# A change to a kernel

A Trainium2 kernel in raw Bass. Each change is traced through the code before it is run; then its result is given, and at the end why.

## The inputs

From the reference program:

~~~python
D_MODEL = 1024
BATCH = 1
SEQ = 512
DEPTH = 2
N_MIXERS = 2
D_FF = 2816
EPS = 1e-6
A_HEADS = 4
A_DK = 128
A_DV = 256
A_QK = A_HEADS * A_DK
A_V = A_HEADS * A_DV
A_CONV = 4
A_CHUNK = 64
A_PROJ = 2 * A_QK + 2 * A_V + 2 * A_HEADS
B_HEADS = 4
B_DH = 128
B_DV = 2 * B_DH
B_QK = B_HEADS * 2 * B_DH
B_V = B_HEADS * B_DV
B_PROJ = 2 * B_QK + B_V
ROPE_THETA = 500000.0
ROPE_DIM = B_DH // 4
Q_BLOCK = 128
N_A = (DEPTH + 1) // 2
N_B = DEPTH // 2
kernel_name = "hybrid_mlstm_diffattn_macaron_adaln"
_drawn_inputs = setup_inputs
def setup_inputs(seed: int = 0) -> dict:
    key = jax.random.key(seed)
    ks = jax.random.split(key, 24)
    f32 = jnp.float32
    def nrm(k, shape, scale):
        return jax.random.normal(k, shape, f32) * scale
    x = nrm(ks[0], (BATCH, SEQ, D_MODEL), 1.0)
    c = nrm(ks[1], (BATCH, D_MODEL), 1.0)
    offs = jax.random.randint(ks[2], (BATCH, 1), 0, 1024, dtype=jnp.int32)
    positions = (offs + jnp.arange(SEQ, dtype=jnp.int32)[None, :]).astype(jnp.int32)
    ada_w = nrm(ks[3], (DEPTH, D_MODEL, 9 * D_MODEL), 0.3 * D_MODEL ** -0.5)
    ada_base = jnp.zeros((DEPTH, 3, 3, D_MODEL), f32).at[:, :, 2, :].set(1.0)
    ada_b = (ada_base + nrm(ks[4], (DEPTH, 3, 3, D_MODEL), 0.02)).reshape(DEPTH, 9 * D_MODEL)
    norm_g = 1.0 + nrm(ks[5], (DEPTH, 3, D_MODEL), 0.02)
    ffn_w13 = nrm(ks[6], (DEPTH, 2, D_MODEL, 2 * D_FF), D_MODEL ** -0.5)
    ffn_w2 = nrm(ks[7], (DEPTH, 2, D_FF, D_MODEL), D_FF ** -0.5)
    a_w_in = nrm(ks[8], (N_A, D_MODEL, A_PROJ), D_MODEL ** -0.5)
    a_conv_w = nrm(ks[9], (N_A, A_CONV, 2 * A_QK), A_CONV ** -0.5)
    a_conv_b = nrm(ks[10], (N_A, 2 * A_QK), 0.02)
    i_bias = nrm(ks[11], (N_A, A_HEADS), 0.1)
    f_bias = jnp.linspace(3.0, 6.0, A_HEADS, dtype=f32)[None, :] + nrm(ks[12], (N_A, A_HEADS), 0.1)
    a_b_if = jnp.concatenate([i_bias, f_bias], axis=-1)
    a_norm_g = 1.0 + nrm(ks[13], (N_A, A_V), 0.02)
    a_w_out = nrm(ks[14], (N_A, A_V, D_MODEL), A_V ** -0.5)
    b_w_in = nrm(ks[15], (N_B, D_MODEL, B_PROJ), D_MODEL ** -0.5)
    b_lam = nrm(ks[16], (N_B, 4, B_DH), 0.1)
    b_norm_g = 1.0 + nrm(ks[17], (N_B, B_DV), 0.02)
    b_w_out = nrm(ks[18], (N_B, B_V, D_MODEL), B_V ** -0.5)
    final_g = 1.0 + nrm(ks[19], (D_MODEL,), 0.02)
    return {"x": x, "c": c, "positions": positions, "ada_w": ada_w, "ada_b": ada_b,
            "norm_g": norm_g, "ffn_w13": ffn_w13, "ffn_w2": ffn_w2,
            "a_w_in": a_w_in, "a_conv_w": a_conv_w, "a_conv_b": a_conv_b, "a_b_if": a_b_if,
            "a_norm_g": a_norm_g, "a_w_out": a_w_out,
            "b_w_in": b_w_in, "b_lam": b_lam, "b_norm_g": b_norm_g, "b_w_out": b_w_out,
            "final_g": final_g}
def setup_inputs(seed=0):
    import zlib
    import numpy as np
    out = dict(_drawn_inputs(seed))
    spreads = {}
    factors = {'a_conv_b': 8.0, 'a_norm_g': 12.773, 'b_norm_g': 23.937, 'final_g': 7.907}
    for name, (base, spread) in spreads.items():
        noise = np.random.default_rng([zlib.crc32(name.encode()), seed]).standard_normal(out[name].shape)
        drawn = base * np.exp(spread * noise) if base else spread * noise
        out[name] = __import__('jax').numpy.asarray(drawn.astype(out[name].dtype))
    for name, factor in factors.items():
        out[name] = (out[name] * factor).astype(out[name].dtype)
    return out
~~~

## The kernel

This version passes the check below. Parts that the changes do not touch are left out, as marked.

~~~python
import math
from contextlib import ExitStack
import numpy as np
import concourse.bass as bass
from concourse import mybir
F32 = mybir.dt.float32
F32R = mybir.dt.float32r
I32 = mybir.dt.int32
ALU = mybir.AluOpType
ACT = mybir.ActivationFunctionType
AX = mybir.AxisListType
P = 128
D = 1024
S = 512
FF = 2816
KT = D // P
FT = FF // P
ST = S // P
HEADS = 4
DK = 128
DV = 256
# ... lines 22 to 30 left out
SLOTS = 4
# ... lines 32 to 34 left out
N13 = 2 * FT
# ... lines 36 to 42 left out
U_F2 = U_F1 + UNITS_FFN
U_B = U_F2 + UNITS_FFN
# ... lines 45 to 56 stand in the diff
N_FFN = (0, 2, 3, 5)
SQUARES = (KT + 1, KT + 4, KT + 1, KT + 1, KT + 4, KT + 1)
SQ_BASE = tuple(sum(SQUARES[:r]) for r in range(SUBS))
# ... lines 60 to 62 left out
Q_A_OUT = 32
Q_B_OUT = 88
# ... lines 65 to 80 left out
        scale = 2.0 ** (10 - math.floor(math.log2(rest)))
# ... lines 82 to 85 left out
def build_trunk(nc, xT, cols, gate_bias, rope_rows, positions, ada, w13, w2, wa, wb, out):
    ctx = ExitStack()
    with ctx:
        def sem(name):
            return ctx.enter_context(nc.semaphore(name))
# ... lines 91 to 93 left out
        def place(name, shape, dt=F32):
            offset = top[0]
            top[0] += (int(np.prod(shape[1:])) * 4 + 31) // 32 * 32
            return at(name, shape, dt, offset)
# ... lines 98 to 103 left out
        buf = [place(f"buf{i}", [P, S]) for i in range(2)]
# ... lines 105 to 119 left out
        ones = place("ones", [P, P])
        ident = place("ident", [P, P])
        mask_st = place("mask_st", [P, P])
        mask_ts = place("mask_ts", [P, P])
        select = place("select", [HEADS, HEADS, P])
# ... lines 125 to 130 stand in the diff
        lam_mul = place("lam_mul", [P, 2])
        lam_exp = place("lam_exp", [P, 2])
# ... lines 133 to 150 left out
        a_qk, a_v, a_o, a_h, neg_m, exp_m = carve(
            [("a_qk", [P, 8, S]), ("a_v", [P, ST, 1024]), ("a_o", [P, 8, S]), ("a_h", [P, 8, S]),
             ("neg_m", [P, HEADS, S]), ("exp_m", [P, HEADS, S])], region, region_end)
        rows = at("rows", [HEADS, 8, S], F32, region + 3 * 16384)
        WT_OFF = (0, 512, 896, 1152)
        a_wt = carve([("a_wt0", [P, 1280]), ("a_wt1", [P, 1280])], ada_region, region)
        b_qk, b_v, b_o, b_at0, b_at1, b_cos, b_sin, b_rot, b_tmp = carve(
            [("b_qk", [P, 16, S]), ("b_v", [P, ST, 1024]), ("b_o", [P, 8, S]),
             ("b_at0", [P, ST, S]), ("b_at1", [P, ST, S]),
             ("b_cos", [ROPE_DIM, S]), ("b_sin", [ROPE_DIM, S]), ("b_rot", [ROPE_DIM, S]),
             ("b_tmp", [ROPE_DIM, S])], region, region_end)
# ... lines 162 to 164 left out
        acc = ctx.enter_context(nc.psum_tensor("acc", [P, 4, S], F32))
        outp = ctx.enter_context(nc.psum_tensor("outp", [P, 2, S], F32))
        stat = ctx.enter_context(nc.psum_tensor("stat", [P, S], F32))
        aux = ctx.enter_context(nc.psum_tensor("aux", [P, S], F32))
# ... lines 169 to 171 left out
        unit_done = sem("unit_done")
        half_done = sem("half_done")
        acc_free = [sem(f"acc_free{i}") for i in range(4)]
        out_free = [sem(f"out_free{i}") for i in range(2)]
# ... lines 176 to 183 left out
        src_ready = sem("src_ready")
# ... lines 185 to 205 left out
        a_qk_ready = sem("a_qk_ready")
        f_arg_ready = sem("f_arg_ready")
        f_log_ready = sem("f_log_ready")
        m_rows_ready = sem("m_rows_ready")
        em_row_ready = sem("em_row_ready")
        u_turned = sem("u_turned")
        u_col_ready = sem("u_col_ready")
        spread_done = sem("spread_done")
        diag_ready = sem("diag_ready")
        decay_ready = sem("decay_ready")
# ... lines 216 to 223 stand in the diff
        s_done = sem("s_done")
# ... lines 225 to 229 left out
        b_sq_ready = sem("b_sq_ready")
        b_ss_done = sem("b_ss_done")
        stored = sem("stored")
# ... lines 233 to 240 stand in the diff
            return aux[:, 0:H2] if half == 0 else stat[:, H2:S]
# ... lines 242 to 351 left out
        def _(pe):
            def three(bank, a_hi, a_lo, b_hi, b_lo, start, stop):
                pe.matmul(bank, a_hi, b_hi, start=start, stop=False)
                pe.matmul(bank, a_hi, b_lo, start=False, stop=False)
# ... lines 356 to 364 stand in the diff
                    last = three(bank, *block_of(base % SLOTS, k), h_hi[:, k, :], h_lo[:, k, :],
                                 k == 0, k == KT - 1)
                last.then_inc(unit_done, 1)
            def first_group(U, T, n):
                for half in range(2):
                    t = tok(half)
                    for pair in range(2):
                        for k in range(KT):
                            if pair == 0:
                                pe.wait_ge(act_lo_ready, Q_IN[n] + 8 * half + k + 1)
# ... lines 375 to 381 stand in the diff
                                    last.then_inc(unit_done, 1)
                            if half == 0 and pair == 1 and k == KT // 2 - 1:
# ... lines 384 to 402 stand in the diff
                        s = u % SLOTS
# ... lines 404 to 410 stand in the diff
                                last = three(acc[:, tt, :], h_hi[:, k, t0:t0 + P], h_lo[:, k, t0:t0 + P],
                                             w_hi[s][:, kk * 512:kk * 512 + 512],
                                             w_lo[s][:, kk * 512:kk * 512 + 512],
                                             k == 0, k == KT - 1)
                        last.then_inc(unit_done, 1)
            def colsum(sums, n):
                for t in range(KT):
                    last = pe.matmul(aux[:, t:t + 1], sums[:, t * P:(t + 1) * P], ones[:, 0:1],
                                     start=True, stop=True)
                last.then_inc(colsum_done, 1)
            def norm_sum(n, half):
# ... lines 422 to 424 left out
                for j in (2 * half, 2 * half + 1):
                    t = slice(j * P, (j + 1) * P)
                    if r >= 0:
                        last = pe.matmul(stat[:, j:j + 1], sumsq[:, t], ones[:, 0:1], start=True, stop=True)
                        continue
                    for k in range(KT):
                        pe.wait_ge(sq_done, k + 1)
                        last = pe.matmul(stat[:, j:j + 1], x_sq[:, k, t], ones[:, 0:1],
# ... lines 433 to 438 left out
            def ffn(p, ada_first, ada_steps):
                U, T, W = U_FFN[p], T_FFN[p], U_FFN[p] + N13
# ... lines 441 to 447 stand in the diff
                            pe.wait_ge(ada_ready, ada_first + i - 1 + more)
# ... lines 449 to 490 left out
                out_tile(KT - 1, 0, tok(1), KT // 2, between=norm_first_half)
# ... lines 492 to 504 stand in the diff
                                         h_hi[:, k, t], h_lo[:, k, t], k == 0, k == KT - 1)
                        last.then_inc(unit_done if half else half_done, 1)
                        if half and s == 4:
                            norm_sum(n, 0)
                        if half and s == 5:
                            spread_rstd(n, 0)
            def mixer_a():
# ... lines 512 to 543 stand in the diff
                    pe.wait_ge(out_free[0], O_A[0] + h + 1)
                    pe.wait_ge(out_free[1], O_A[1] + h + 1)
# ... lines 546 to 552 stand in the diff
                            c0 = h * DV + d * P
# ... lines 554 to 570 stand in the diff
            def mixer_b():
# ... lines 572 to 585 stand in the diff
                def turn(n):
                    h, i = divmod(n, ST)
                    pe.wait_ge(p_ready, n + 1)
                    pe.wait_ge(out_free[n % 2], O_B[n % 2] + n // 2 + 1)
                    for j in range(i + 1):
                        last = pe.transpose(outp[:, n % 2, j * P:(j + 1) * P],
                                            b_p[n % 2][:, 0, j * P:(j + 1) * P], ident[:, :])
                    last.then_inc(turned, 1)
                def mix(h):
                    for j in range(2):
                        pe.wait_ge(out_free[j], O_B[j] + 1 + 2 * h + 2)
                    if h:
                        pe.wait_ge(b_o_ready, h)
                    for d, bank in enumerate((stat, aux)):
                        c0 = h * DV + d * P
                        for j in range(ST):
                            last = pe.matmul(bank[:, j * P:S], b_v[:, j, c0:c0 + P],
                                             b_at[h % 2][:, j, j * P:S], start=j == 0, stop=j == ST - 1)
                    last.then_inc(pv_done, 1)
                pe.wait_ge(rope_done, 16)
                for n in range(4 * HEADS + 2):
                    if n < 4 * HEADS:
                        scores(n)
                    if 1 <= n <= 4 * HEADS:
# ... lines 610 to 617 stand in the diff
            pe.wait_ge(lam_mul_ready, 1)
            pe.matmul(aux[:, 16:18], ones[:, :], lam_mul[:, :], start=True, stop=True).then_inc(lam_sum_done, 1)
# ... lines 620 to 633 left out
        def _(act):
            def high_part(base, more=0, n=1024):
                act.wait_ge(raw_loaded[base % RAWS], 16 * (base // RAWS + 1) + (16 // RAWS) * more)
                if base >= SLOTS:
                    act.wait_ge(unit_done, base + more - SLOTS + 1)
                act.activation(w_hi[base % SLOTS][:, 0:n], raw[base % RAWS][:, 0:n], ACT.Copy)\
                   .then_inc(hi_ready, 1)
# ... lines 641 to 672 left out
            def ffn(p):
                U, T, r = U_FFN[p], T_FFN[p], N_FFN[p]
                def step(i, more):
                    for j in range(2):
                        u, f = U + 4 * i + 2 * j, 2 * i + j
                        F = FT * p + f
                        act.wait_ge(unit_done, u + 1 + 4 * more)
                        if F >= 2:
                            act.wait_ge(g_lo_ready, F - 1 + 2 * more)
# ... lines 682 to 688 stand in the diff
                        high_part(u + 5, 4 * more)
# ... lines 690 to 701 left out
                def last_tile(half):
                    bank = 1 - half
# ... lines 704 to 711 left out
            def out_projection(U, T, r):
# ... lines 713 to 723 stand in the diff
            def mixer_a():
# ... lines 725 to 731 stand in the diff
                act.activation(rows[:, 5, :], rows[:, 3, :], ACT.Exp).then_inc(act_step, 1)
                act.wait_ge(act_step, 1)
                act.activation(rows[:, 6, :], rows[:, 5, :], ACT.Ln, bias=1.0).then_inc(f_log_ready, 1)
# ... lines 735 to 752 stand in the diff
                        u = u_col[:, 4 * j + h:4 * j + h + 1]
                        o = WT_OFF[j]
                        ins = act.activation(a_wt[h % 2][:, o:o + P], buf[h % 2][:, j * P:(j + 1) * P],
                                             ACT.Exp, bias=u)
                        if j < ST - 1:
# ... lines 758 to 771 stand in the diff
                    act.activation(squares[:, 2 * h:2 * h + 2, :], h_src[:, 2 * h:2 * h + 2, :], ACT.Square)\
                       .then_inc(sq_rdy, 1)
                for h in range(HEADS):
                    act.wait_ge(ss_done, h + 1)
                    act.activation(std[:, h, :], acc[:, h, :], ACT.Sqrt, bias=eps[:, 0:1], scale=1.0 / DV)\
                       .then_inc(acc_free[h], 1)
# ... lines 778 to 785 left out
            def mixer_b():
                U, T = U_B, T_B
                for t in range(16):
                    high_part(U + t + 4)
                    act.wait_ge(unit_done, U + t + 1)
                    act.activation(b_qk[:, t, :], acc[:, t % 4, :], ACT.Copy,
                                   scale=DK ** -0.5 if t < 8 else 1.0)\
# ... lines 793 to 798 left out
                def exps(n):
                    h, i = divmod(n, ST)
                    act.wait_ge(max_ready, n + 1)
                    if n >= 2:
# ... lines 803 to 809 stand in the diff
                def keep(n):
                    h, i = divmod(n, ST)
# ... lines 812 to 822 left out
                squares_and_roots(b_o, lambda h: act.wait_ge(b_o_ready, h + 1), b_qk, b_sq_ready, b_ss_done,
# ... lines 824 to 830 stand in the diff
            act.dma_start(rope_row[:, :], rope_rows).then_inc(small_loaded, 16)
# ... lines 832 to 834 left out
            for k in range(KT):
                act.activation(x_sq[:, k, :], x[:, k, :], ACT.Square).then_inc(sq_done, 1)
# ... lines 837 to 851 left out
        def _(dve):
            chain = [0]
            def link(ins):
                chain[0] += 1
                ins.then_inc(dve_step, 1)
                dve.wait_ge(dve_step, chain[0])
            def colv(name, k, n=1):
                return col[:, COLS[name] + k:COLS[name] + k + n]
            def lows(q, bias, make, t=slice(0, S)):
                def low(k):
                    dve.wait_ge(act_hi_ready, q + k + 1)
                    hi = h_hi[:, k, t].bitcast(F32)
                    if bias is None:
                        ins = dve.tensor_tensor(h_lo[:, k, t], buf[k % 2][:, t], hi, ALU.subtract)
# ... lines 866 to 924 left out
            def ada_half(sl, first, more=0):
                for k in range(first, first + 4):
# ... lines 927 to 931 left out
                    else:
                        dve.wait_ge(ada_used, a + 8 * more)
                        ins = dve.scalar_tensor_tensor(out=ada_acc[:, :], in0=ada_raw[k % 2][:, :],
# ... lines 935 to 937 left out
            def ffn(p, ada_first, ada_steps):
                U, T, r = U_FFN[p], T_FFN[p], N_FFN[p]
                def step(i, more, halves, evac):
                    for j in range(2):
# ... lines 942 to 948 stand in the diff
                        if isinstance(more, int):
# ... lines 950 to 960 left out
                done = 1
                if ada_steps > 1:
                    with dve.Fori(0, ada_steps - 1) as i:
                        step(1, i, True, True)
                    done = ada_steps
# ... lines 966 to 990 left out
            def out_projection(U, r):
                prepare_residual(r, 1.0)
                for o in range(4):
                    dve.wait_ge(unit_done, U + o + 1)
                    residual(r, o, o, acc[:, o % 4, :], acc_free[o % 4])
                for o in range(4, KT):
                    dve.wait_ge(half_done, HALVES[r] + o - 4 + 1)
                    residual(r, o, o, acc[:, o % 4, tok(0)], acc_free[o % 4], tok(0))
                def second_half():
                    for o in range(4, KT):
                        dve.wait_ge(unit_done, U + o + 1)
                        residual(r, o + 4, o, acc[:, o % 4, tok(1)], acc_free[o % 4], tok(1))
                return second_half
# ... lines 1004 to 1009 left out
            def mixer_a():
                U, T = U_A, T_A
                for t in range(8):
# ... lines 1013 to 1018 left out
                    for back in range(1, TAPS):
                        ins = dve.scalar_tensor_tensor(out=y[:, back:S], in0=p[:, 0:S - back],
# ... lines 1021 to 1044 left out
                dve.tensor_tensor(R[5], R[1], R[3], ALU.add).then_inc(m_rows_ready, 1)
                v_evac(U + 9, a_v)
# ... lines 1047 to 1053 stand in the diff
                                      neg_m[:, h, :].rearrange("p (j k) -> p j k", k=P),
                                      mask_st[:, :].unsqueeze(1).broadcast_to([P, ST, P]), ALU.add)\
                       .then_inc(diag_ready, 1)
                def weights(h):
                    dve.wait_ge(decay_ready, h + 1)
                    for j in range(ST):
                        dve.wait_ge(st_done, 4 * h + j + 1)
                        w = a_wt[h % 2][:, WT_OFF[j]:WT_OFF[j] + S - j * P]
                        dve.scalar_tensor_tensor(out=w, in0=acc[:, j, 0:S - j * P], scalar=DK ** -0.5, in1=w,
                                                 op0=ALU.mult, op1=ALU.mult)\
# ... lines 1064 to 1070 stand in the diff
                    dve.wait_ge(dve_step, chain[0])
                    dve.tensor_tensor(rstd[:, :], aux[:, :], rstd[:, :], ALU.max).then_inc(den_read, 1)
                    dve.wait_ge(den_read, h + 1)
                    link(dve.reciprocal(sq[:, :], rstd[:, :]))
# ... lines 1075 to 1100 stand in the diff
                C, Sn, A, B = b_cos[:, :], b_sin[:, :], b_rot[:, :], b_tmp[:, :]
# ... lines 1102 to 1113 left out
                dve.tensor_scalar(Sn, A, rope_row[:, 1:2], None, ALU.mult).then_inc(trig_arg, 1)
                link(dve.scalar_tensor_tensor(out=B, in0=A, scalar=-1.0, in1=A, op0=ALU.mult, op1=ALU.min))
                dve.tensor_scalar(C, B, math.pi / 2, None, ALU.add).then_inc(trig_arg, 1)
            def mixer_b():
                U, T = U_B, T_B
                trig_tables()
# ... lines 1120 to 1126 stand in the diff
                    chain[0] += 1
                    link(dve.tensor_tensor(b_rot[:, :], b_rot[:, :], b_sin[:, :], ALU.mult))
                    dve.tensor_tensor(q, b_tmp[:, :], b_rot[:, :], ALU.add).then_inc(rope_done, 1)
# ... lines 1130 to 1133 left out
                        chain[0] += 1
# ... lines 1135 to 1141 stand in the diff
                    link(dve.tensor_reduce(row_max[:, n % 2, :], acc[:, b:b + 2, 0:(i + 1) * P], AX.X, ALU.max))
                    dve.tensor_scalar(neg_max[:, n % 2, :], row_max[:, n % 2, :], -1.0, None, ALU.mult)\
                       .then_inc(max_ready, 1)
                def combine(n):
                    h, i = divmod(n, ST)
# ... lines 1147 to 1153 stand in the diff
                    dve.scalar_tensor_tensor(out=pr[:, 0, 0:N], in0=pr[:, 0, 0:N], scalar=inv[:, 0:1],
                                             in1=pr[:, 1, 0:N], op0=ALU.mult, op1=ALU.add).then_inc(p_ready, 1)
                def keep(h):
                    dve.wait_ge(pv_done, h + 1)
                    dve.tensor_copy(b_o[:, 2 * h, :], stat[:, :]).then_inc(dve_step, 1)
# ... lines 1159 to 1168 left out
                        keep((n - 6) // 4)
# ... lines 1170 to 1176 stand in the diff
                                             op0=ALU.mult, op1=ALU.mult).then_inc(src_ready, 1)
                lows(Q_B_OUT, None, make)
                return out_projection(U + 24, 4)
            for j in range(2):
                dve.memset(outp[:, j, :], 0.0).then_inc(out_free[j], 1)
# ... lines 1182 to 1190 left out
            for sl, sums in enumerate((ada_acc, early_acc)):
                for k in range(KT):
# ... lines 1193 to 1197 left out
                    else:
                        dve.wait_ge(early_used, n)
                        ins = dve.scalar_tensor_tensor(out=sums[:, :], in0=early_ada[:, n, :],
# ... lines 1201 to 1273 left out
~~~

## The check

Each version is built for the chip and then run in the instruction-level simulator with its race detector on. The run must end, and the outputs must be finite and agree with the reference within bounds. A version can fail by a data race, a semaphore race, a deadlock, NaN or inf, wrong values, a read of memory that it has not written, or a refusal by the build. The simulator fills memory that was never written with NaN and refuses most reads of bytes that still belong to an earlier tile.

## Change 1, to the kernel above

~~~diff
--- before.py
+++ after.py
@@ -45,12 +45,17 @@
 U_F3 = U_B + UNITS_B
 U_END = U_F3 + UNITS_FFN
 U_FFN = (U_F0, U_F1, U_F2, U_F3)
-T_A = N13
-T_F1 = T_A + 64
-T_F2 = T_F1 + N13
-T_B = T_F2 + N13
-T_F3 = T_B + 72
-T_FFN = (0, T_F1, T_F2, T_F3)
+def more_uses(before, *uses):
+    return tuple(b + u for b, u in zip(before, uses))
+T_F0 = (0, 0, 0, 0)
+T_A = more_uses(T_F0, *[N13 // 4] * 4)
+T_A_OUT = more_uses(T_A, 10, 10, 10, 10)
+T_F1 = more_uses(T_A_OUT, 3, 3, 3, 3)
+T_F2 = more_uses(T_F1, *[N13 // 4] * 4)
+T_B = more_uses(T_F2, *[N13 // 4] * 4)
+T_B_OUT = more_uses(T_B, 15, 15, 15, 15)
+T_F3 = more_uses(T_B_OUT, 3, 3, 3, 3)
+T_FFN = (T_F0, T_F1, T_F2, T_F3)
 O_FFN = ((0, 0), (9, 8), (14, 12), (27, 24))
 O_A = (5, 4)
 O_B = (19, 16)
@@ -125,6 +130,9 @@
         eps = place("eps", [P, 1])
         std_col = place("std_col", [P, ST])
         inv_col = place("inv_col", [P, ST])
+        head_std = place("head_std", [P, HEADS * ST])
+        head_inv = place("head_inv", [P, HEADS * ST])
+        ag_col = place("ag_col", [P, 8])
         rows_one = place("rows_one", [HEADS, S])
         gbias = place("gbias", [HEADS, 2])
         rope_row = place("rope_row", [ROPE_DIM, 2])
@@ -216,8 +224,14 @@
         st_done = sem("st_done")
         av_done = sem("av_done")
         den_read = sem("den_read")
+        a_o_ready = sem("a_o_ready")
+        gated_ready = sem("gated_ready")
         a_sq_ready = sem("a_sq_ready")
         a_ss_done = sem("a_ss_done")
+        a_std_ready = sem("a_std_ready")
+        a_inv_ready = sem("a_inv_ready")
+        a_inv_spread = sem("a_inv_spread")
+        a_factor_ready = sem("a_factor_ready")
         trig_arg = sem("trig_arg")
         trig_ready = sem("trig_ready")
         rope_done = sem("rope_done")
@@ -233,8 +247,8 @@
         dve_step = sem("dve_step")
         act_step = sem("act_step")
         pool_step = sem("pool_step")
-        def read_out(eng, use):
-            eng.wait_ge(acc_free[use % 4], use // 4 + 1)
+        def read_out(eng, T, n):
+            eng.wait_ge(acc_free[n % 4], T[n % 4] + n // 4 + 1)
         def tok(half):
             return slice(half * H2, (half + 1) * H2)
         def rstd_bank(half):
@@ -356,9 +370,9 @@
                 return pe.matmul(bank, a_lo, b_hi, start=False, stop=stop)
             def block_of(s, n):
                 return w_hi[s][:, n * P:(n + 1) * P], w_lo[s][:, n * P:(n + 1) * P]
-            def take_acc(use):
-                if use >= 4:
-                    pe.wait_ge(acc_free[use % 4], use // 4)
+            def take_acc(T, n):
+                if T[n % 4] + n // 4:
+                    pe.wait_ge(acc_free[n % 4], T[n % 4] + n // 4)
             def unit(base, more, bank):
                 pe.wait_ge(lo_ready, base + more + 1)
                 for k in range(KT):
@@ -375,7 +389,7 @@
                             for s in (2 * pair, 2 * pair + 1):
                                 if half == 0 and k == 0:
                                     pe.wait_ge(lo_ready, U + s + 1)
-                                    take_acc(T + s)
+                                    take_acc(T, s)
                                 last = three(acc[:, s, t], *block_of((U + s) % SLOTS, k),
                                              h_hi[:, k, t], h_lo[:, k, t], k == 0, k == KT - 1)
                                 if half == 1 and k == KT - 1:
@@ -384,19 +398,21 @@
                                 spread_rstd(n, 1)
                         if half == 0 and pair == 0 and n:
                             norm_sum(n, 1)
-            def out_first_group(U, T, q):
+            def out_first_group(U, T, q, before):
                 for s, k in [(s, k) for k in range(KT - 2) for s in range(4)] + \
                             [(s, k) for s in range(4) for k in range(KT - 2, KT)]:
                     if s == 0:
+                        if k in before:
+                            before[k]()
                         pe.wait_ge(act_lo_ready, q + k + 1)
                     if k == 0:
                         pe.wait_ge(lo_ready, U + s + 1)
-                        take_acc(T + s)
+                        take_acc(T, s)
                     last = three(acc[:, s, :], *block_of((U + s) % SLOTS, k),
                                  h_hi[:, k, :], h_lo[:, k, :], k == 0, k == KT - 1)
                     if k == KT - 1:
                         last.then_inc(unit_done, 1)
-            def v_groups(U, T):
+            def v_groups(U, T, first):
                 for half in range(2):
                     for m in range(4):
                         u = U + 4 * half + m
@@ -404,7 +420,7 @@
                         pe.wait_ge(lo_ready, u + 1)
                         for tt in range(ST):
                             if m == 0:
-                                take_acc(T + 4 * half + tt)
+                                take_acc(T, first + 4 * half + tt)
                             for kk in range(2):
                                 k = 2 * m + kk
                                 t0 = tt * P
@@ -441,7 +457,7 @@
                 first_group(U, T, N_FFN[p])
                 def step(i, more, with_ada):
                     for k in range(4):
-                        pe.wait_ge(acc_free[k], T // 4 + i + more)
+                        pe.wait_ge(acc_free[k], T[k] + i + more)
                         unit(U + 4 * i + k, 4 * more, acc[:, k, :])
                         if k == 1 and with_ada:
                             pe.wait_ge(ada_used, 8 * (ada_first - EARLY + i + more))
@@ -492,13 +508,12 @@
                 if p == 3:
                     norm_sum(n, 1)
                     spread_rstd(n, 1)
-            def out_projection(U, T, q, n):
-                out_first_group(U, T, q)
+            def out_projection(U, T, q, n, before):
+                out_first_group(U, T, q, before)
                 for half in range(2):
                     t = tok(half)
                     for s in range(4, 8):
-                        use = T + s + 4 * half
-                        take_acc(use)
+                        take_acc(T, s + 4 * half)
                         pe.wait_ge(lo_ready, U + s + 1)
                         for k in range(KT):
                             last = three(acc[:, s % 4, t], *block_of((U + s) % SLOTS, k),
@@ -512,32 +527,25 @@
                 U, T = U_A, T_A
                 first_group(U, T, 1)
                 for s in range(4, 8):
-                    take_acc(T + s)
+                    take_acc(T, s)
                     unit(U + s, 0, acc[:, s % 4, :])
                 pe.wait_ge(ada_ready, EARLY + ADA_F0)
                 unit(U + 8, 0, aux[:, :])
-                v_groups(U + 9, T + 8)
-                for s in range(8):
-                    take_acc(T + 16 + s)
-                    unit(U + 17 + s, 0, acc[:, s % 4, :])
-                pe.wait_ge(m_rows_ready, 1)
-                for j in range(ST):
-                    last = pe.transpose(stat[:, 4 * j:4 * j + 4], rows[:, 2, j * P:(j + 1) * P],
-                                        ident[0:HEADS, 0:HEADS])
-                last.then_inc(u_turned, 1)
-                for h in range(HEADS):
-                    take_acc(T + 24 + h)
-                    pe.matmul(acc[:, h, :], select[:, h, :], rows[:, 4, :], start=True, stop=True)\
-                      .then_inc(spread_done, 1)
-                pe.wait_ge(em_row_ready, 1)
-                for h in range(HEADS):
-                    take_acc(T + 28 + h)
-                    pe.matmul(acc[:, h, :], select[:, h, :], rows[:, 6, :], start=True, stop=True)\
-                      .then_inc(spread_done, 1)
-                pe.wait_ge(a_qk_ready, 8)
+                v_groups(U + 9, T, 8)
+                def o_tile(t):
+                    if t == 0:
+                        pe.wait_ge(u_col_ready, 1)
+                    else:
+                        pe.wait_ge(a_o_ready, t)
+                    unit(U + 17 + t, 0, stat[:, :])
+                def spread_row(row, first):
+                    for h in range(HEADS):
+                        take_acc(T, first + h)
+                        pe.matmul(acc[:, h, :], select[:, h, :], rows[:, row, :], start=True, stop=True)\
+                          .then_inc(spread_done, 1)
                 def scores(h):
                     for j in range(ST):
-                        take_acc(T + 32 + 4 * h + j)
+                        take_acc(T, 24 + 4 * h + j)
                         pe.matmul(acc[:, j, 0:S - j * P], a_qk[:, 4 + h, j * P:(j + 1) * P],
                                   a_qk[:, h, j * P:S], start=True, stop=True).then_inc(st_done, 1)
                 def mix(h):
@@ -546,7 +554,7 @@
                     if h:
                         pe.wait_ge(den_read, h)
                     for j in range(ST):
-                        read_out(pe, T + 32 + 4 * h + j)
+                        read_out(pe, T, 24 + 4 * h + j)
                         w = a_wt[h % 2][:, WT_OFF[j]:WT_OFF[j] + S - j * P]
                         pe.matmul(aux[:, j * P:S], ones[:, :], w, start=j == 0, stop=j == ST - 1)
                         for d in range(2):
@@ -554,17 +562,61 @@
                             last = pe.matmul(outp[:, d, j * P:S], a_v[:, j, c0:c0 + P], w,
                                              start=j == 0, stop=j == ST - 1)
                     last.then_inc(av_done, 1)
+                def head_sum(h, bank):
+                    pe.wait_ge(a_sq_ready, h + 1)
+                    for j in range(ST):
+                        for d in range(2):
+                            last = pe.matmul(bank[:, ST * h + j:ST * h + j + 1],
+                                             a_qk[:, 4 * d + h, j * P:(j + 1) * P], ones[:, 0:1],
+                                             start=d == 0, stop=d == 1)
+                    last.then_inc(a_ss_done, 1)
+                def spread_inverse(h, bank):
+                    pe.wait_ge(a_inv_ready, h + 1)
+                    pe.matmul(bank, ones[:, :], neg_m[:, h, :], start=True, stop=True)\
+                      .then_inc(a_inv_spread, 1)
+                pe.wait_ge(m_rows_ready, 1)
+                for j in range(ST):
+                    last = pe.transpose(stat[:, 4 * j:4 * j + 4], rows[:, 2, j * P:(j + 1) * P],
+                                        ident[0:HEADS, 0:HEADS])
+                last.then_inc(u_turned, 1)
+                spread_row(4, 16)
+                o_tile(0)
+                pe.wait_ge(em_row_ready, 1)
+                spread_row(6, 20)
+                pe.wait_ge(a_qk_ready, 8)
                 scores(0)
-                for h in range(HEADS):
-                    if h + 1 < HEADS:
-                        scores(h + 1)
-                    mix(h)
-                head_sums(a_qk, T + 48, a_sq_ready, a_ss_done)
-                out_projection(U + 25, T + 52, Q_A_OUT, 2)
-            def head_sums(squares, T, ready, done):
+                o_tile(1)
+                scores(1)
+                mix(0)
+                o_tile(2)
+                scores(2)
+                o_tile(3)
+                mix(1)
+                o_tile(4)
+                scores(3)
+                o_tile(5)
+                mix(2)
+                o_tile(6)
+                take_acc(T, 40 + 2)
+                head_sum(0, acc[:, 2, :])
+                head_sum(1, acc[:, 2, :])
+                o_tile(7)
+                for h in range(2):
+                    take_acc(T, 40 + h)
+                    spread_inverse(h, acc[:, h, :])
+                pe.wait_ge(a_std_ready, 2)
+                head_sum(2, acc[:, 2, :])
+                mix(3)
+                take_acc(T, 40 + 3)
+                spread_inverse(2, acc[:, 3, :])
+                pe.wait_ge(a_factor_ready, 3)
+                pe.wait_ge(a_std_ready, 3)
+                out_projection(U + 25, T_A_OUT, Q_A_OUT, 2,
+                               {3: lambda: head_sum(3, aux), 5: lambda: spread_inverse(3, aux[:, :])})
+            def head_sums(squares, T, first, ready, done):
                 for h in range(HEADS):
                     pe.wait_ge(ready, h + 1)
-                    take_acc(T + h)
+                    take_acc(T, first + h)
                     pe.matmul(acc[:, h, :], ones[:, :], squares[:, 2 * h, :], start=True, stop=False)
                     pe.matmul(acc[:, h, :], ones[:, :], squares[:, 2 * h + 1, :], start=False, stop=True)\
                       .then_inc(done, 1)
@@ -572,14 +624,14 @@
                 U, T = U_B, T_B
                 first_group(U, T, 4)
                 for s in range(4, 16):
-                    take_acc(T + s)
+                    take_acc(T, s)
                     unit(U + s, 0, acc[:, s % 4, :])
-                v_groups(U + 16, T + 16)
+                v_groups(U + 16, T, 16)
                 def scores(n):
                     h, i = divmod(n, ST)
                     for c in range(2):
-                        use = T + 24 + 2 * n + c
-                        take_acc(use)
+                        use = 24 + 2 * n + c
+                        take_acc(T, use)
                         pe.matmul(acc[:, use % 4, 0:(i + 1) * P], b_qk[:, 2 * h + c, i * P:(i + 1) * P],
                                   b_qk[:, 8 + 2 * h + c, 0:(i + 1) * P], start=True, stop=True)\
                           .then_inc(s_done, 1)
@@ -610,8 +662,8 @@
                         turn(n - 1)
                     if n >= 5 and (n - 5) % 4 == 0:
                         mix((n - 5) // 4)
-                head_sums(b_qk, T + 56, b_sq_ready, b_ss_done)
-                out_projection(U + 24, T + 60, Q_B_OUT, 5)
+                head_sums(b_qk, T, 56, b_sq_ready, b_ss_done)
+                out_projection(U + 24, T_B_OUT, Q_B_OUT, 5, {})
             pe.wait_ge(pool_consts, 6)
             norm_sum(0, 0)
             norm_sum(0, 1)
@@ -682,7 +734,7 @@
                         act.activation(buf[j][:, :], acc[:, 2 * j, :], ACT.Silu)\
                            .then_inc(acc_free[2 * j], 1)
                         high_part(u + 4, 4 * more)
-                        act.wait_ge(acc_free[2 * j + 1], T // 4 + i + 1 + more)
+                        act.wait_ge(acc_free[2 * j + 1], T[2 * j + 1] + i + 1 + more)
                         dst = g_hi[:, f, :] if isinstance(more, int) else \
                             g_hi[:, bass.ds(2 * more + f, 1), :].rearrange("p a s -> p (a s)")
                         act.activation(dst, buf[j][:, :], ACT.Copy).then_inc(g_hi_ready, 1)
@@ -713,11 +765,11 @@
                 act.preload_act_table(ACT.Sqrt)
                 for o in range(4):
                     high_part(U + o + 4)
-                    read_out(act, T + o)
+                    read_out(act, T, o)
                     square(r, o, x[:, o, :])
                 def last_tiles(half):
                     for o in range(4, KT):
-                        read_out(act, T + o + 4 * half)
+                        read_out(act, T, o + 4 * half)
                         square(r, o + 4 * half, x[:, o, tok(half)], tok(half))
                 last_tiles(0)
                 return lambda: last_tiles(1)
@@ -725,7 +777,7 @@
                 U, T = U_A, T_A
                 for t in range(8):
                     high_part(U + t + 4)
-                    read_out(act, T + t)
+                    read_out(act, T, t)
                     act.activation(a_qk[:, t, :], buf[t % 2][:, :], ACT.Silu).then_inc(a_qk_ready, 1)
                 high_part(U + 12)
                 act.wait_ge(f_arg_ready, 1)
@@ -735,18 +787,15 @@
                 v_evac(U + 9, a_v)
                 act.wait_ge(m_rows_ready, 1)
                 act.activation(rows[:, 6, :], rows[:, 5, :], ACT.Exp, scale=-1.0).then_inc(em_row_ready, 1)
-                for t in range(8):
-                    act.wait_ge(unit_done, U + 17 + t + 1)
-                    act.activation(a_o[:, t, :], acc[:, t % 4, :], ACT.Sigmoid).then_inc(acc_free[t % 4], 1)
-                    high_part(U + 17 + t + 4)
-                for n, dst in ((0, neg_m), (1, exp_m)):
+                def keep_rows(n, dst):
                     for h in range(HEADS):
                         act.wait_ge(spread_done, 4 * n + h + 1)
                         act.activation(dst[:, h, :], acc[:, h, :], ACT.Copy).then_inc(acc_free[h], 1)
-                act.wait_ge(u_col_ready, 1)
-                for h in range(HEADS):
+                def o_gate(t):
+                    act.wait_ge(unit_done, U + 17 + t + 1)
+                    act.activation(a_o[:, t, :], stat[:, :], ACT.Tanh, scale=0.5).then_inc(a_o_ready, 1)
+                def decays(h):
                     act.wait_ge(diag_ready, h + 1)
-                    read_out(act, T + 24 + h)
                     if h >= 2:
                         act.wait_ge(av_done, h - 1)
                     for j in range(ST):
@@ -758,14 +807,59 @@
                             ins = act.activation(a_wt[h % 2][:, o + P:o + S - j * P],
                                                  neg_m[:, h, (j + 1) * P:S], ACT.Exp, bias=u)
                     ins.then_inc(decay_ready, 1)
-                act.wait_ge(st_done, 16)
-                def wait_head(h):
+                def head_square(h):
                     for d in range(2):
                         act.wait_ge(out_free[d], O_A[d] + 1 + h + 1)
-                squares_and_roots(a_h, wait_head, a_qk, a_sq_ready, a_ss_done, exp_m)
+                    act.activation(a_qk[:, h:h + 5:4, :], a_h[:, 2 * h:2 * h + 2, :], ACT.Square)\
+                       .then_inc(a_sq_ready, 1)
+                def head_root(h, n, bank):
+                    act.wait_ge(a_ss_done, h + n)
+                    cs = slice(ST * h, ST * (h + n))
+                    act.activation(head_std[:, cs], bank[:, cs], ACT.Sqrt, bias=eps[:, 0:1], scale=1.0 / DV)\
+                       .then_inc(a_std_ready, n)
+                def keep_factor(h, bank):
+                    act.wait_ge(a_inv_spread, h + 1)
+                    act.activation(exp_m[:, h, :], bank, ACT.Copy).then_inc(a_factor_ready, 1)
+                keep_rows(0, neg_m)
+                decays(0)
+                o_gate(0)
+                high_part(U + 21)
+                keep_rows(1, exp_m)
+                decays(1)
+                o_gate(1)
+                high_part(U + 22)
+                decays(2)
+                o_gate(2)
+                high_part(U + 23)
+                head_square(0)
+                o_gate(3)
+                high_part(U + 24)
+                decays(3)
+                o_gate(4)
+                high_part(U + 25)
+                head_square(1)
+                o_gate(5)
+                high_part(U + 26)
+                o_gate(6)
+                high_part(U + 27)
+                head_square(2)
+                head_root(0, 2, acc[:, 2, :])
+                high_part(U + 28)
+                keep_factor(0, acc[:, 0, :])
+                keep_factor(1, acc[:, 1, :])
+                head_root(2, 1, acc[:, 2, :])
+                o_gate(7)
+                act.preload_act_table(ACT.Sqrt)
+                keep_factor(2, acc[:, 3, :])
                 for k in range(KT):
                     split_high(Q_A_OUT + k, k)
-                return out_projection(U + 25, T + 52, 1)
+                    if k == 3:
+                        head_square(3)
+                    if k == 4:
+                        head_root(3, 1, aux)
+                    if k == 5:
+                        keep_factor(3, aux[:, :])
+                return out_projection(U + 25, T_A_OUT, 1)
             def squares_and_roots(h_src, wait_head, squares, sq_rdy, ss_done, std):
                 for h in range(HEADS):
                     wait_head(h)
@@ -803,7 +897,7 @@
                         act.wait_ge(turned, n - 1)
                         act.wait_ge(p_ready, n - 1)
                     for c in range(2):
-                        b = (T + 24 + 2 * n + c) % 4
+                        b = (24 + 2 * n + c) % 4
                         act.activation(b_p[n % 2][:, c, 0:(i + 1) * P], acc[:, b, 0:(i + 1) * P], ACT.Exp,
                                        bias=neg_max[:, n % 2, c:c + 1], accum_out=row_sum[:, n % 2, c:c + 1])\
                            .then_inc(acc_free[b], 1)
@@ -824,7 +918,7 @@
                                   b_at0)
                 for k in range(KT):
                     split_high(Q_B_OUT + k, k)
-                return out_projection(U + 24, T + 60, 4)
+                return out_projection(U + 24, T_B_OUT, 4)
             act.dma_start(col[:, :], cols).then_inc(col_loaded, 16)
             act.dma_start(x[:, :, :], xT).then_inc(x_loaded, 16)
             act.dma_start(gbias[:, :], gate_bias).then_inc(small_loaded, 16)
@@ -942,7 +1036,7 @@
                         u, f = U + 4 * i + 2 * j, 2 * i + j
                         F = FT * p + f
                         dve.wait_ge(unit_done, u + 2 + 4 * more)
-                        dve.wait_ge(acc_free[2 * j], T // 4 + i + 1 + more)
+                        dve.wait_ge(acc_free[2 * j], T[2 * j] + i + 1 + more)
                         dve.tensor_tensor(buf[j][:, :], buf[j][:, :], acc[:, 2 * j + 1, :], ALU.mult)\
                            .then_inc(acc_free[2 * j + 1], 1)
                         dve.wait_ge(g_hi_ready, F + 1 + 2 * more)
@@ -1047,7 +1141,7 @@
                 dve.wait_ge(u_turned, 1)
                 dve.tensor_copy(u_col[:, :], stat[:, 0:ST * HEADS]).then_inc(u_col_ready, 1)
                 def diagonal(h):
-                    read_out(dve, T + 24 + h)
+                    read_out(dve, T, 16 + h)
                     if h >= 2:
                         dve.wait_ge(decay_ready, h - 1)
                     dve.tensor_tensor(buf[h % 2][:, :].rearrange("p (j k) -> p j k", k=P),
@@ -1064,7 +1158,7 @@
                            .then_inc(acc_free[j], 1)
                 def heads_out(h):
                     dve.wait_ge(av_done, h + 1)
-                    read_out(dve, T + 28 + h)
+                    read_out(dve, T, 20 + h)
                     dve.scalar_tensor_tensor(out=rstd[:, :], in0=aux[:, :], scalar=-1.0, in1=exp_m[:, h, :],
                                              op0=ALU.mult, op1=ALU.max).then_inc(dve_step, 1)
                     chain[0] += 1
@@ -1075,26 +1169,52 @@
                     for d in range(2):
                         dve.tensor_tensor(a_h[:, 2 * h + d, :], outp[:, d, :], sq[:, :], ALU.mult)\
                            .then_inc(out_free[d], 1)
+                def gated(t):
+                    dve.wait_ge(a_o_ready, t + 1)
+                    dve.scalar_tensor_tensor(out=a_o[:, t, :], in0=a_o[:, t, :], scalar=1.0,
+                                             in1=a_h[:, t, :], op0=ALU.add, op1=ALU.mult)\
+                       .then_inc(gated_ready, 1)
+                def inverse(h):
+                    cs = slice(ST * h, ST * h + ST)
+                    dve.wait_ge(a_std_ready, h + 1)
+                    link(dve.reciprocal(head_inv[:, cs], head_std[:, cs]))
+                    dve.tensor_tensor(neg_m[:, h, :].rearrange("p (j k) -> p j k", k=P),
+                                      ident[:, :].unsqueeze(1).broadcast_to([P, ST, P]),
+                                      head_inv[:, cs].unsqueeze(2).broadcast_to([P, ST, P]), ALU.mult)\
+                       .then_inc(a_inv_ready, 1)
+                link(dve.tensor_scalar(ag_col[:, :], colv("a_norm_g", 0, 8), 0.5, None, ALU.mult))
                 diagonal(0)
                 diagonal(1)
-                for h in range(HEADS):
-                    weights(h)
-                    if h + 2 < HEADS:
-                        diagonal(h + 2)
-                    if h >= 1:
-                        heads_out(h - 1)
-                heads_out(HEADS - 1)
+                weights(0)
+                diagonal(2)
+                weights(1)
+                diagonal(3)
+                heads_out(0)
+                weights(2)
+                heads_out(1)
+                weights(3)
+                gated(0)
+                gated(1)
+                heads_out(2)
+                inverse(0)
+                inverse(1)
+                for t in range(2, 6):
+                    gated(t)
                 def make(t):
                     h = t // 2
-                    if t % 2 == 0:
-                        read_out(dve, T + 48 + h)
-                        link(dve.reciprocal(neg_m[:, h, :], exp_m[:, h, :]))
-                    dve.wait_ge(out_free[t % 2], O_A[t % 2] + 1 + h + 1)
-                    link(dve.scalar_tensor_tensor(out=buf[t % 2][:, :], in0=a_h[:, t, :],
-                                                  scalar=colv("a_norm_g", t), in1=neg_m[:, h, :],
-                                                  op0=ALU.mult, op1=ALU.mult))
-                    dve.tensor_tensor(buf[t % 2][:, :], buf[t % 2][:, :], a_o[:, t, :], ALU.mult)\
-                       .then_inc(src_ready, 1)
+                    if t == 2:
+                        inverse(2)
+                    if t == 4:
+                        heads_out(3)
+                    if t == 6:
+                        gated(6)
+                        gated(7)
+                        inverse(3)
+                    dve.wait_ge(a_factor_ready, h + 1)
+                    dve.wait_ge(gated_ready, t + 1)
+                    dve.scalar_tensor_tensor(out=buf[t % 2][:, :], in0=a_o[:, t, :],
+                                             scalar=ag_col[:, t:t + 1], in1=exp_m[:, h, :],
+                                             op0=ALU.mult, op1=ALU.mult).then_inc(src_ready, 1)
                 lows(Q_A_OUT, None, make)
                 return out_projection(U + 25, 1)
             def trig_tables():
@@ -1120,7 +1240,7 @@
                 dve.wait_ge(trig_ready, 2)
                 swap = [(n + HALF) % ROPE_DIM for n in range(ROPE_DIM)]
                 for t in range(16):
-                    read_out(dve, T + t)
+                    read_out(dve, T, t)
                     q = b_qk[0:ROPE_DIM, t, :]
                     link(dve.stream_shuffle(b_rot[:, :], q, swap))
                     dve.tensor_tensor(b_tmp[:, :], q, b_cos[:, :], ALU.mult).then_inc(dve_step, 1)
@@ -1135,7 +1255,7 @@
                 v_evac(U + 16, b_v)
                 def maxima(n):
                     h, i = divmod(n, ST)
-                    b = (T + 24 + 2 * n) % 4
+                    b = (24 + 2 * n) % 4
                     dve.wait_ge(s_done, 2 * n + 2)
                     diag = acc[:, b:b + 2, i * P:(i + 1) * P]
                     link(dve.tensor_tensor(diag, diag, mask_ts[:, :].unsqueeze(1).broadcast_to([P, 2, P]), ALU.add))
@@ -1147,7 +1267,7 @@
                     N = (i + 1) * P
                     inv, pr = row_inv[:, n % 2, :], b_p[n % 2]
                     for c in range(2):
-                        read_out(dve, T + 24 + 2 * n + c)
+                        read_out(dve, T, 24 + 2 * n + c)
                     link(dve.reciprocal(inv, row_sum[:, n % 2, :]))
                     link(dve.tensor_tensor(inv[:, 1:2], inv[:, 1:2], neg_lam[:, :], ALU.mult))
                     link(dve.tensor_scalar(pr[:, 1, 0:N], pr[:, 1, 0:N], inv[:, 1:2], None, ALU.mult))
@@ -1170,7 +1290,7 @@
                 def make(t):
                     h = t // 2
                     if t % 2 == 0:
-                        read_out(dve, T + 56 + h)
+                        read_out(dve, T, 56 + h)
                         link(dve.reciprocal(b_at1[:, h, :], b_at0[:, h, :]))
                     dve.scalar_tensor_tensor(out=buf[t % 2][:, :], in0=b_o[:, t, :],
                                              scalar=bg_col[:, t % 2:t % 2 + 1], in1=b_at1[:, h, :],
~~~

### Trace

1. The hunks, in order.
 - Constants: scalar `T_*` become per-bank tuples.
 - New tiles `head_std`, `head_inv` [P,16] and `ag_col` [P,8]. New semaphores `a_o_ready`, `gated_ready`, `a_std_ready`, `a_inv_ready`, `a_inv_spread`, `a_factor_ready`.
 - `read_out`/`take_acc` take (T, n).
 - PE: `out_first_group` gains `before`; mixer A is reordered, o tiles go to `stat`, head sums become columns, and inverses spread through `neg_m`.
 - ACT: Tanh gate, per-head squares into `a_qk`, roots, factors into `exp_m`.
 - DVE: `gated`, `inverse`, a new `make`.
 - Mixer B: renumbering only.

2. Bank counts. N13 = 44, so T_A is 11 per bank. Mixer A before the projection:
 - q/k tiles n=0..7: 2 per bank.
 - v n=8..15: 2.
 - spread rows 16..23: 2.
 - scores 24..39: 4.
 - That is 10, and `T_A_OUT` adds 10. Uses 40+h belong to the projection's numbering: `take_acc(T, 42)` waits acc_free[2] >= 11+10 = 21, that is, all scores of bank 2 read.
 The projection has 4 + 4 + 4 = 12 uses, 3 per bank. Mixer B: 16 + 8 + 32 + 4 = 60, 15 per bank. These agree.

3. Do extra uses of acc banks 0, 1, 2, 3 (inverse and head sums) release without an increment? `keep_factor` increments only `a_factor_ready`, `head_root` only `a_std_ready`. The projection's `take_acc(T_A_OUT, s)` waits for 21, already met; safety rests on `a_factor_ready >= 3` (banks 0, 1, 3) and `a_std_ready >= 3` (bank 2). Both precede `out_projection` on PE. Closed.

4. `stat` uses. u_turned transposes write stat[:,0:16]; DVE copies to `u_col`, inc `u_col_ready`. `o_tile(0)` waits that. Later o tiles wait `a_o_ready >= t`, incremented by the Tanh that read stat. After `o_tile(7)`, `norm_sum(n,0)` in the projection writes stat columns at s == 4. Its lead lines are left out, but it waits on the residual squares, which ACT makes after `o_gate(7)` in its own order and release by semaphore. Closed. Before: the transposes write stat after `norm_sum(1, ...)` and `spread_rstd`; this ordering is as before, through `m_rows_ready`.

5. Unit numbering. `unit_done` must count U+17+t. The PE order of units is o tiles 0..7 interleaved with matmuls that do not touch `unit_done`. ACT's `high_part(base)` waits unit_done >= base-3: U+21 needs o_tile 0 done (U+18). `high_part(U+24)` needs U+21, o tile 3; it follows `o_gate(3)`. `high_part(U+28)` needs U+25, o_tile(7), and comes after `head_root(0,2)`, before `o_gate(7)`. `high_part(U+12)` runs after q/k; the v evacuation's own four (13..20) are in omitted `v_evac`, where earlier code also ended with `high_part(U+21)` at t=0 of the o loop. Consistent. After it the projection's `high_part(U+25+4)` = U+29 follows U+28. Good.

6. Deadlock, PE against ACT and DVE.
 - `spread_row(4)` uses acc 16..19, needing v evacuations. `o_tile(0)` needs u_col.
 - `spread_row(6)` uses 20..23, needing acc_free after `keep_rows(0)`: ACT does that first.
 - ACT `decays(0)` needs `diag_ready` 1: DVE `diagonal(0)` needs `read_out(T,16)`, bank 0 at 11+5 = 16; `keep_rows(0)` gives it (11+2+2+1). Met.
 - `scores(0)` n=24 needs 11+6 = 17, from `keep_rows(1)`; ACT reaches it after `o_gate(0)` and `high_part(U+21)`. PE issued `o_tile(0)` earlier. `o_tile(1)` needs `a_o_ready` 1.
 - `scores(1)` n=28 needs weights(0), which needs `decay_ready` 1. DVE runs diagonal(0), diagonal(1), weights(0). Good.
 - `diagonal(2)` needs decay_ready 1, `diagonal(3)` decay_ready 2; ACT `decays(1)` precedes `o_gate(1)`. Good.
 - `mix(0)` needs weights(0). ACT `decays(2)` needs diag 3 and av_done 1: mix(0), after scores(1), after weights(0). Good.
 - `o_tile(2)` needs o_gate(1). `scores(2)` needs weights(1). `o_tile(3)` needs a_o_ready 3.
 - ACT `head_square(0)` needs heads_out(0): DVE after weights(1), diagonal(3), which are met. `o_gate(3)` then.
 - `mix(1)` needs den_read 1 and out_free from heads_out(0). `decays(3)` needs av_done 2: mix(1) precedes o_tile(4). Good.
 - DVE weights(2) needs decay 3 and scores(2). heads_out(1) needs mix(1). weights(3) needs decays(3) and `scores(3)`, after o_tile(4), which needs o_gate(3). `scores(3)` needs weights(2). Good.
 - `o_tile(5)` needs o_gate(4). ACT `head_square(1)` needs heads_out(1). `mix(2)` needs weights(2), heads_out(1). `o_tile(6)` needs o_gate(5).

7. Second half.
 - PE `take_acc(T,42)` needs weights(3). `head_sum(0)`, `head_sum(1)` need squares 0 and 1. `o_tile(7)` needs o_gate(6): ACT after head_square(1), fine.
 - ACT `head_square(2)` needs heads_out(2), from mix(2). `head_root(0,2)` waits a_ss_done 2. `high_part(U+28)` needs o_tile 7, done.
 - `spread_inverse(0)` needs DVE `inverse(0)`, after gated(0), gated(1), heads_out(2) and a_std 2. Then `keep_factor(0)`, `keep_factor(1)`. PE waits a_std 2, then head_sum(2), needing square 2. `head_root(2,1)` waits a_ss_done 3. `o_gate(7)`.
 - PE mix(3) needs weights(3), heads_out(2). Take acc 43. `spread_inverse(2)` needs DVE `inverse(2)`, called in `make(2)`.
 - DVE before that: gated(2..5) need a_o_ready 6, then make(0), make(1) need factor 1. In `lows`, make order relative to `low` is left out; `low(k)` waits ACT's `split_high(k)`, and ACT reaches split_high(0) only after `keep_factor(2)`, which needs inverse(2), i.e. `make(2)`. With two buffers, buf[t%2] at make(2) overwrites buf[0], read by split_high(0) and low(0).

8. So does `make(2)` wait for low(0)/split_high(0) before `inverse(2)`? If `lows` runs make(0), make(1), low(0), make(2), a cycle forms: DVE low(0) waits `act_hi_ready` from split_high(0); ACT sits in `keep_factor(2)` on `a_inv_spread` 3; PE sits in `spread_inverse(2)` on `a_inv_ready` 3; DVE is at low(0). The lines after the printed head of `lows` are left out. What is printed: `def low(k)` is a separate function, so make is likely called ahead of a lagging low. A lag of one gives make(0), make(1), low(0), make(2), low(1). A lag of two cannot have make(2) before low(0), since both use buf[0] and low reads `buf[k % 2]`.

9. Test that against the buffer claim. low(0) computes `buf[0] - hi`, so buf[0] must hold source 0 when it runs; make(2) writes buf[0]. Within make(2), `inverse(2)` precedes the write, yet low(0) is a separate call that must have been issued before make(2) is called at all, unless `make` were called otherwise; the printed `bias is None` subtraction uses `buf[k % 2][:, t]`. A program order with make(2) before low(0) would give wrong low parts.

10. Check ACT's position again: `keep_factor(2, acc[:, 3, :])` stands before `for k in range(KT): split_high(Q_A_OUT + k, k)`. It waits `a_inv_spread >= 3`. The only third increment is PE `spread_inverse(2, acc[:, 3, :])`, waiting `a_inv_ready >= 3`. The increments come from `inverse(0)`, `inverse(1)`, then `inverse(2)` under `if t == 2`. Nothing else feeds it. And `low(0)` waits `act_hi_ready >= Q_A_OUT + 1` = 33, which only ACT's split_high for that q supplies (each q counts KT highs in sequence). The circle has no outside source.

11. The other `make` hooks have the same shape but close: `make(4)` needs mix(3) only. `make(6)` calls inverse(3), needing head_root(3) after split_high(4), which needs src 5; PE head_sum(3) at k=3 needs square 3 after split_high(3), which needs heads_out(3) from make(4). With low(4) before make(6), consistent. Spread at k=5 needs inverse(3), while PE waits act_lo for k=5; low(5) waits split_high(5), which precedes keep_factor(3). No circle there.

12. Other risks: `head_sum` columns on acc[2] use start/stop per column in turn, closing each before the next. Operands are legal: Tanh to SBUF, broadcast ident multiply on DVE. 0.5·(1+tanh(x/2)) equals the sigmoid, the 0.5 folded in `ag_col`. Ranking: the step 8–10 circle is met on every schedule, in mixer A before its projection, before any output. Forecast: the run stops with DVE, ACT and PE waiting on one another.

Verdict before the run: it deadlocks (chance of passing: 14 in 100).

### Result

The version deadlocked.

~~~text
DeadlockException: Deadlock detected!
simulate(): machine quiescent with 16 timeline(s) still parked — deadlock:
  Core 0: DVE waits for ACT, ACT waits for PE, PE waits for DVE.
  The program has branches, so an instruction said to be still to come may never run.
  Core 0: DVE is stuck at I-9331 (TensorTensor, kernel.py:959): act_hi_ready (Sem121) is 32 and must be >= 33. ACT I-7505 (Activation, kernel.py:696) would add 1, but comes 1 instruction after I-7503, where ACT is stuck; 79 more instructions would a
~~~

## Trying a fix

Step 10 found this circle. DVE's TensorTensor I-9331 is `low(0)`, with `act_hi_ready` at 32 of 33; I-7503 is likely `keep_factor(2)`, just before `split_high`. The message is cut after ACT's entry. `inverse(2)` must come before `lows`; there `keep_factor(2)` also stays ahead of the splits.

~~~diff
--- before.py
+++ after.py
@@ -1201,8 +1201,7 @@
                 for t in range(2, 6):
                     gated(t)
+                inverse(2)
                 def make(t):
                     h = t // 2
-                    if t == 2:
-                        inverse(2)
                     if t == 4:
                         heads_out(3)
~~~

`inverse(2)` now waits only for `a_std_ready` 3, which follows `head_sum(2)` and `head_root(2, 1)`; neither needs a source tile. The decays have finished reading `neg_m`. `heads_out(3)` stays in `make(4)` and needs only `mix(3)`. What remains is the path first run now: the hooks at k = 3 and k = 5, the reuse of `aux`, and `gated(6)`, which relies on earlier waits for `a_h`. These trace clean, although parts of `lows` are left out. Chance of passing: 84 in 100.

The patched version passed the check.

The run confirms that moving `inverse(2)` out of `make` opens the circle; the patched version was not run on a chip. The patch cures the fault. DVE now waits for `a_std_ready` 3 before it makes sources 0 and 1, an overlap given up. "`inverse(2)` must come before `lows`" is false: `keep_factor(2)` behind the splits of tiles 0 and 1 would also do. "needs only `mix(3)`" is false: `heads_out(3)` also waits for `acc_free[3]`, already met. "The message is cut after ACT's entry" is false: it is cut inside DVE's entry, and the entries of ACT and PE are not printed. That ACT stands at `keep_factor(2)` and PE at `spread_inverse(2)` follows from the printed code, the summary line and the patched run.

## Why change 1 failed

An engine may not wait, ahead of a step in its own program order, for a result that another engine produces only after that step. Before the change, `make` took the reciprocal on DVE itself, from roots that ACT had made before its first split, so nothing made inside `make` was awaited ahead of `split_high`.

A chip would hang too (not run): the code's own semaphore waits form the circle. The rule comes from the code; the Trainium skill's page on debugging hangs names an unsatisfiable set of semaphore waits as a usual cause.

The trace in hindsight. The trace's forecast was right, and steps 8 to 10 decided it.

Step 5 is false in "the v evacuation's own four (13..20)": 13 to 20 is eight, matching the eight units of `v_groups`.

Step 11 is false in "`make(4)` needs mix(3) only": `make(4)` also has `dve.wait_ge(a_factor_ready, h + 1)`, which is 3 at h = 2, so it depends on `keep_factor(2, ...)` as well.

Steps 8 and 9 inferred the order of `make` and `low` from the two buffers, because the rest of `lows` is left out; the message's wait supports it. Steps 4 and 5 also leaned on left-out lines for `norm_sum` and `v_evac`. The patched version settles that no second circle stops the simulator.

To carry over. When a change moves a producer behind a wait in its engine's program order, as in a per-tile callback that runs after an earlier buffer is released, check that the step which ends that wait does not itself stand behind a wait for the producer's result, on any engine.
